# Two-layer block: gated recurrent heads, retention with convolution, and squared-ReLU MLPs

A Trainium2 kernel in Tile, and a series of changes to it. Each change is traced through the code, then its result is given.

The kernel runs a recurrent mixer with eight heads, an MLP, a second mixer of four retention heads and four convolution groups, and a second MLP over 1024 tokens of width 1024. Weight slabs are loaded on the sync queue, split into F32R high and low parts on the scalar and vector or GpSimd engines, and multiplied as three matmuls per product by `mm3`. Large SBUF tiles come from `Slots`, a first-in-first-out list of 50 tags with one buffer each; half-width scratch comes from the eight-buffer `tmp` ring, and PSUM is two tags of four banks. Deferred work is queued with `self.at` and runs inside `self.tick`, which `unit` calls twice, so side work is traced between matmul groups. The framework derives every semaphore from the traced order of reads and writes and releases a tile after its last traced access.

## The inputs

The reference program's inputs, by name, type and shape:

~~~text
x: float32 [1, 1024, 1024]
norm_mix: float32 [1, 1024]
norm_mlp: float32 [1, 1024]
norm_final: float32 [1024]
hgrn_w_in: float32 [1, 1024, 4096]
hgrn_lower_bound: float32 [1, 1024]
hgrn_out_norm: float32 [1, 1024]
hgrn_w_out: float32 [1, 1024, 1024]
attn_w_qkv: float32 [0, 1024, 9216]
attn_w_out: float32 [0, 1024, 1024]
mlp_w1: float32 [1, 1024, 4096]
mlp_w2: float32 [1, 4096, 1024]
norm1_g_2: float32 [1024]
w_in_2: float32 [1024, 3584]
conv_w_2: float32 [3, 512]
conv_norm_g_2: float32 [512]
ret_norm_g_2: float32 [512]
w_out_2: float32 [1024, 1024]
norm2_g_2: float32 [1024]
w_up_2: float32 [1024, 4096]
w_down_2: float32 [4096, 1024]
final_norm_g_2: float32 [1024]
~~~

## The kernel

This version passes the check below. Parts that the changes do not touch are left out, as marked.

~~~python
from collections import defaultdict, deque
from contextlib import ExitStack
import numpy as np
import concourse.bacc as bacc
import concourse.bass as bass
import concourse.tile as tile
from concourse import mybir
from concourse.bass_utils import run_bass_kernel_spmd
F32 = mybir.dt.float32
F32R = mybir.dt.float32r
I32 = mybir.dt.int32
U8 = mybir.dt.uint8
AF = mybir.ActivationFunctionType
ALU = mybir.AluOpType
MUL, ADD, SUB, MAX = ALU.mult, ALU.add, ALU.subtract, ALU.max
AX = mybir.AxisListType
P = 128
T = 1024
D = 1024
KT = 8
HALF = 512
NCH = 8
EPS = 1e-6
HEAD_SCALE = float(np.float32(128.0) ** np.float32(-0.5))
N_SLOTS = 50
N_TMP = 8
N_LOOK = 2
N_SLABS = 204
FIRST_MLP, SECOND_MLP = 40, 140
MLP_SLABS = 64
SCAN_AT = (0, 0, 2, 5, 7, 8, 10, 12, 15, 16, 21, 24)
RETENTION_AT = (2, 4, 5, 5, 13, 14)
CONV_NORM_AT = (2, 4, 5)
CONV_SPLIT_AT = (55, 56, 59, 59)
GATE_AT = (0, 1)
INPUT_AT = (0, 0, 1, 4, 1, 3)
W1_AT = (0, 3, 4, 4, 4, 4)
W2_FIRST_AT = (0, 0, 2, 2, 4, 4)
W2_AT = (5, 7, 9, 13, 12, 11)
LOAD_W_AT = (4, 3)
EIGHTH0_AT = (5, 12, 7, 15, 10, 17, 12, 15, 11, 17, 14, 18, 14, 18)
EIGHTH_AT = (15, 21, 13, 18, 20, 22, 21, 24, 22, 25, 25, 27, 26, 28)
HIDDEN_AT = (1, 0, 2)
RESIDUAL_AT = (5, 3)
TAIL_AT = (35, 37, 45, 43, 47, 49, 55, 55, 40, 48)
COMBINE_AT = (13, 18, 23, 23)
INPUT_BY = "GGVV"
# ... lines 48 to 51 left out
HIDDEN_BY = "GVVV"
EIGHTHS = (3, 0, 1, 2, 4, 5, 6)
STORED_SPLIT = ("one",)
B4 = (1, 4)
M_16, M_DIAG, M_N = 768, 896, 1152
C_IDENT, C_ONES = 0, 128
C_NMIX, C_NMLP, C_NFIN, C_LB, C_ONORM, C_N1, C_N2, C_FIN = (256 + 8 * i for i in range(8))
C_CW, C_CG, C_RG, C_ZETA, C_BLK = 320, 332, 336, 340, 344
C_N = 346
class Slots:
# ... lines 62 to 66 left out
    def get(self, name, dt=F32, shape=(P, T)):
        if not self.ready:
            raise RuntimeError(f"no slot is left for {name}")
        i = self.ready.popleft()
        self.count += 1
        t = self.pool.tile(list(shape), dt, tag=f"s{i}", name=f"{name}_{self.count}")
        self.where[id(t)] = (i, t, name)
        return t
    def put(self, *tiles):
        for t in tiles:
            self.ready.append(self.where.pop(id(t))[0])
class Kernel:
    def __init__(self, tc, ctx, x, w, consts, masks, tab, out):
# ... lines 80 to 83 left out
        cp = ctx.enter_context(tc.tile_pool(name="consts", bufs=1))
        self.cp = cp
        self.sm = ctx.enter_context(tc.tile_pool(name="small", bufs=2))
        self.tp = ctx.enter_context(tc.tile_pool(name="tmp", bufs=N_TMP))
        self.slots = Slots(ctx.enter_context(tc.tile_pool(name="slots", bufs=1)), N_SLOTS)
        self.acc = ctx.enter_context(tc.tile_pool(name="acc", bufs=4, space=bass.MemoryType.PSUM))
        self.ps2 = ctx.enter_context(tc.tile_pool(name="ps2", bufs=4, space=bass.MemoryType.PSUM))
# ... lines 91 to 93 left out
        self.stage = {}
        self.split = {}
        self.next_load = 0
        self.next_split = 0
        self.next_use = 0
        self.look = N_LOOK
        self.limit = FIRST_MLP
        self.dram = ctx.enter_context(tc.tile_pool(name="dram", bufs=1, space=bass.MemoryType.DRAM))
    def by(self, letters):
        return [{"G": self.nc.gpsimd, "V": self.nc.vector}[c] for c in letters]
    def nm(self, s):
        self.n += 1
        return f"{s}{self.n}"
    def tmp(self, shape=(P, HALF), dt=F32):
        return self.tp.tile(list(shape), dt, tag="tmp", name=self.nm("tmp"))
    def bank(self, shape=(P, HALF)):
        return self.ps2.tile(list(shape), F32, tag="ps2", name=self.nm("ps"))
    def accb(self):
        return self.acc.tile([P, HALF], F32, tag="acc", name=self.nm("acc"))
    def col(self, i, n=1):
        return self.cs[:, i:i + n]
    def at(self, delay, fn):
        self.plan[self.slot + delay].append(fn)
    def tick(self):
        while self.slot in self.plan:
            for fn in self.plan.pop(self.slot):
                fn()
        self.slot += 1
    def drain(self):
        while self.plan:
            self.tick()
    def load_next(self):
        i = self.next_load
        self.next_load += 1
        t = self.slots.get("w")
        self.nc.sync.dma_start(t, self.w_dram[i])
        self.stage[i] = t
    def load_to(self, n):
        while self.next_load < n:
            self.load_next()
    def split_next(self):
        i = self.next_split
        self.next_split += 1
        st = self.stage.pop(i)
        hi, lo = self.split[i] = (self.slots.get("hi", F32R), self.slots.get("lo", F32R))
        self.nc.scalar.copy(hi, st)
        self.low.tensor_tensor(lo, st, hi.bitcast(F32), op=SUB)
        self.slots.put(st)
    def split_of(self, src):
        hi = self.slots.get("hi", F32R)
        lo = self.slots.get("lo", F32R)
        self.nc.scalar.copy(hi, src)
        self.low.tensor_tensor(lo, src, hi.bitcast(F32), op=SUB)
        return hi, lo
    def use(self, n=1):
        i = self.next_use
        self.next_use += n
        while self.next_split < min(i + n, self.limit):
            self.split_next()
        for _ in range(self.next_split, min(i + max(n, self.look + 1), self.limit)):
            self.at(1, self.split_next)
        while self.next_load < min(i + max(n, self.look + 1) + 2, self.limit + 2):
            self.load_next()
        return [self.split.pop(j) for j in range(i, i + n)]
    def done(self, ws):
        for hi, lo in ws:
            self.slots.put(hi, lo)
    def mm3(self, ps, ah, al, bh, bl, start, stop):
        mm = self.nc.tensor.matmul
        mm(ps, lhsT=ah, rhs=bh, start=start, stop=False)
        mm(ps, lhsT=ah, rhs=bl, start=False, stop=False)
        mm(ps, lhsT=al, rhs=bh, start=False, stop=stop)
    def unit(self, w, src, half):
        hi, lo = w
        ps = self.accb()
        tk = slice(half * HALF, (half + 1) * HALF)
        for k in range(KT):
            xh, xl = src[k]
            c = slice(k * P, (k + 1) * P)
            self.mm3(ps, hi[:, c], lo[:, c], xh[:, tk], xl[:, tk], k == 0, k == KT - 1)
            if k == 3:
                self.tick()
        self.tick()
        return ps
    def unit_b(self, ws, src, pair, ps=None):
        if ps is None:
            ps = self.accb()
        for j in range(2):
            self.col_b(ws, src, 2 * pair + j, range(KT), ps[:, j * 256:(j + 1) * 256])
            self.tick()
        return ps
    def col_b(self, ws, src, t, ks, ps, ends=(0, KT - 1)):
        for k in ks:
            hi, lo = ws[k // 4]
            xh, xl = src[k]
            c = slice((k % 4) * 256, (k % 4 + 1) * 256)
            tk = slice(t * P, (t + 1) * P)
            self.mm3(ps, xh[:, tk], xl[:, tk], hi[:, c], lo[:, c], k == ends[0], k == ends[1])
    def rsqrt(self, ss, n, scale, square=False, engine=None):
        ve = engine or self.nc.vector
        ms = self.sm.tile([P, n], F32, tag=f"ms{n}", name=self.nm("ms"))
        z = self.sm.tile([P, n], F32, tag=f"z{n}", name=self.nm("z"), bufs=4)
        t = self.sm.tile([P, n], F32, tag=f"t{n}", name=self.nm("t"))
        dv = self.nc.vector
        dv.tensor_scalar(ms, ss, scale, EPS, op0=MUL, op1=ADD)
        dv.tensor_scalar(z.bitcast(I32), ms.bitcast(I32), -0.5, 1597463007.0, op0=MUL, op1=ADD)
        for _ in range(3):
            ve.tensor_tensor(t, z, z, op=MUL)
            if engine is None:
                ve.scalar_tensor_tensor(t, t, -0.5, ms, op0=MUL, op1=MUL)
                ve.scalar_tensor_tensor(z, t, 1.5, z, op0=ADD, op1=MUL)
            else:
                ve.tensor_tensor(t, t, ms, op=MUL)
                ve.tensor_scalar(t, t, -0.5, 1.5, op0=MUL, op1=ADD)
                ve.tensor_tensor(z, t, z, op=MUL)
        if square:
            ve.tensor_tensor(z, z, z, op=MUL)
        return z
    def square_in(self, xt, j, half, sqs, gain=1.0, engine=None, late=False):
        tk = slice(half * HALF, (half + 1) * HALF)
        if j == 0:
# ... lines 215 to 218 left out
        def add():
            (engine or self.nc.vector).tensor_tensor(sqs[:, tk], sqs[:, tk], s, op=ADD)
        return add if late else add()
    def split_x(self, xt, gain, u, half, late=False):
        tk = slice(half * HALF, (half + 1) * HALF)
        uh, ul = u
        self.nc.scalar.activation(uh[:, tk], xt[:, tk], AF.Copy, scale=gain)
        def low():
            self.nc.vector.scalar_tensor_tensor(ul[:, tk], xt[:, tk], gain, uh[:, tk].bitcast(F32), op0=MUL, op1=SUB)
        return low if late else low()
    def stats(self, sqs, chunks, ps=None):
        if ps is None:
            ps = self.bank()
        for c in chunks:
            t = slice(c * P, (c + 1) * P)
            self.nc.tensor.matmul(ps[:, c:c + 1], lhsT=sqs[:, t], rhs=self.col(C_ONES), start=True, stop=True)
        return ps
    def spread(self, z, n):
        b = self.tmp()
        bv = b.rearrange("p (c k) -> p c k", k=P)[:, :n]
        self.nc.vector.tensor_tensor(bv, self.ident[:, None, :].to_broadcast([P, n, P]),
                                     z[:, :, None].to_broadcast([P, n, P]), op=MUL)
        return b
    def turn(self, b, n=4):
        ps = self.bank()
        self.nc.tensor.matmul(ps[:, :n * P], lhsT=self.cs[:, C_ONES:C_ONES + P], rhs=b[:, :n * P], start=True, stop=True)
        return ps
    def norm_rows(self, sqs, half, rb, square=False, delay=2, then=None):
        ps = self.stats(sqs, range(4 * half, 4 * half + 4))
        z = self.rsqrt(ps[:, 4 * half:4 * half + 4], 4, 1.0 / D, square)
        b = self.spread(z, 4)
        def fin():
            pr = self.turn(b)
            self.nc.scalar.copy(rb[:, half * HALF:(half + 1) * HALF], pr)
            if then is not None:
                then()
        self.at(delay, fin)
        return z
    def hgrn_scan(self, h, qf, kr, f, v):
# ... lines 258 to 272 left out
        def queries(i, half, tot):
            b = B4[i]
            n = HALF // (4 * b)
            r = st[i, half] = S.get("r")
            rv = r[:, :768].rearrange("p (v n b) -> p v n b", v=6, b=b)
            g = slice(half * n, (half + 1) * n)
            qv = qf.rearrange("p (n j b) -> p j n b", j=4, b=b)[:, :, g]
            dv = tot.rearrange("p (n j) -> p j n", j=4)[:, :, g, None]
            if i == 0:
                ve.tensor_tensor(rv[:, 0:3], qv[:, 1:4], dv[:, 1:4], op=MUL)
            else:
                nc.scalar.copy(rv[:, 0:3], qv[:, 1:4])
            ve.tensor_tensor(rv[:, 3:5], rv[:, 1:3], dv[:, 1:3].to_broadcast([P, 2, n, b]), op=MUL)
            ve.tensor_tensor(rv[:, 5], rv[:, 4], dv[:, 1].to_broadcast([P, n, b]), op=MUL)
        def advance(i, half, tot):
            b = B4[i]
            n = HALF // (4 * b)
            r = st.pop((i, half))
            rv = r[:, :768].rearrange("p (v n b) -> p v n b", v=6, b=b)
            g = slice(half * n, (half + 1) * n)
            qv = qf.rearrange("p (n j b) -> p j n b", j=4, b=b)[:, :, g]
            d0 = tot.rearrange("p (n j) -> p j n", j=4)[:, 0:1, g, None].to_broadcast([P, 2, n, b])
            if i == 0:
                ve.tensor_tensor(qv[:, 0], qv[:, 0], d0[:, 0], op=MUL)
            ve.tensor_tensor(qv[:, 1], rv[:, 0], d0[:, 0], op=MUL)
            ve.tensor_tensor(qv[:, 2:4], rv[:, 3::2], d0, op=MUL)
            S.put(r)
        def scores(i):
            b = B4[i]
            ps = self.bank()[:, :384]
            pv = ps.rearrange("p (v x) -> p v x", v=6)
            for t in range(0, T, 32):
                rv = st[i, t // HALF][:, :768].rearrange("p (v x) -> p v x", v=6)
                r, c, x = t % P, t // P * 8, t % HALF // 4
                mm(pv[r:r + 32, :, c:c + 8], lhsT=kr[:, t:t + 32], rhs=rv[:, :, x:x + 8], start=True, stop=True)
            def keep():
                mask = self.masks[:, i * 384:(i + 1) * 384].rearrange("p (v m b) -> p v m b", v=6, b=b)
                pm = ps.rearrange("p (v m b) -> p v m b", v=6, b=b)
                av = ac.rearrange("p (m j b) -> p j m b", j=4, b=b)
                for j, v0, v1 in ((1, 0, 3), (2, 3, 5), (3, 5, 6)):
                    ve.copy_predicated(av[:, j:], mask[:, v0:v1], pm[:, v0:v1])
            return keep
        def totals(i, tot):
            b = B4[i]
            n = T // (4 * b)
            tv = tot.rearrange("p (n j) -> p n j", j=4)
            e = self.tmp()
            ev = e[:, :2 * n].rearrange("p (n j) -> p n j", j=2)
            new = st["tots"][:, st["off"]:st["off"] + n]
            st["off"] += n
            ve.tensor_tensor(ev[:, :, 1], tv[:, :, 2], tv[:, :, 3], op=MUL)
            ve.tensor_tensor(ev[:, :, 0], tv[:, :, 1], ev[:, :, 1], op=MUL)
            ve.tensor_tensor(new, tv[:, :, 0], ev[:, :, 0], op=MUL)
            return new, ev
        def keys(i, tot, ev):
            b = B4[i]
            n = T // (4 * b)
            tv = tot.rearrange("p (n j) -> p n j", j=4)
            kv = kr.rearrange("p (n j b) -> p n j b", j=4, b=b)
            nc.gpsimd.tensor_tensor(kv[:, :, 0:2], kv[:, :, 0:2], ev[:, :, :, None].to_broadcast([P, n, 2, b]), op=MUL)
            nc.gpsimd.tensor_tensor(kv[:, :, 2], kv[:, :, 2], tv[:, :, 3:4].to_broadcast([P, n, b]), op=MUL)
        def level0():
            for half in range(2):
                queries(0, half, f)
            st["d1"], st["e0"] = totals(0, f)
        def level1():
            keep = scores(0)
            keys(0, f, st["e0"])
            for half in range(2):
                advance(0, half, f)
                queries(1, half, st["d1"])
            keep()
            st["tot"], st["e1"] = totals(1, st["d1"])
            S.put(f)
        def level2():
            keep = scores(1)
            keys(1, st["d1"], st["e1"])
            for half in range(2):
                advance(1, half, st["d1"])
            keep()
        def level(b):
            n = T // (2 * b)
            ps = self.bank()
            qv = qf.rearrange("p (n two b) -> p n two b", two=2, b=b)
            kv = kr.rearrange("p (n two b) -> p n two b", two=2, b=b)
            if b == 16:
                pv = small(ps, lambda t: qv[:, t // (2 * b):(t + 32) // (2 * b), 1, :], 16)
                ve.copy_predicated(ac.rearrange("p (n two b) -> p n two b", two=2, b=b)[:, :, 1, :],
                                   self.masks[:, M_16:M_DIAG].rearrange("p (n b) -> p n b", b=b),
                                   pv.rearrange("p (n b) -> p n b", b=b))
            else:
                av = a.rearrange("p (n two b) -> p n two b", two=2, b=b)
                nb = P // (2 * b)
                for c in range(NCH):
                    for j in range(nb):
                        r = slice(2 * b * j, 2 * b * j + b)
                        mm(ps[r, c * b:(c + 1) * b], lhsT=kv[:, c * nb + j, 0, :], rhs=qv[:, c * nb + j, 1, :],
                           start=True, stop=True)
                for j in range(nb):
                    r = slice(2 * b * j, 2 * b * j + b)
                    nc.scalar.copy(av[r, j::nb, 1, :], ps[r, :NCH * b].rearrange("p (n b) -> p n b", b=b))
            tv = st["tot"].rearrange("p (n two) -> p n two", two=2)
            new = st["tots"][:, st["off"]:st["off"] + n]
            ve.tensor_tensor(new, tv[:, :, 0], tv[:, :, 1], op=MUL)
            nc.vector.tensor_tensor(kv[:, :, 0, :], kv[:, :, 0, :], tv[:, :, 1:2].to_broadcast([P, n, b]), op=MUL)
            nc.vector.tensor_tensor(qv[:, :, 1, :], qv[:, :, 1, :], tv[:, :, 0:1].to_broadcast([P, n, b]), op=MUL)
            st["off"] += n
            st["tot"] = new
            if b == 16:
                for r in range(0, P, 32):
                    nc.scalar.copy(a3[r:r + 32, :, r:r + 32], ac[r:r + 32].rearrange("p (c t) -> p c t", t=32))
# ... lines 384 to 391 left out
        def outs():
            st["o"] = self.outputs(a3, v, qf, st["s"])
            S.put(v, qf, st["s"])
            st["z"] = self.head_norm(st["o"])
        def scale():
            st["os"] = self.scaled_heads(*st["z"])
        def final():
# ... lines 399 to 406 left out
        for i, fn in enumerate((krt, states, outs, scale, final)):
            self.at(t[7 + i], fn)
    def transpose7(self, src, dst, scale):
        for g in range(2):
            n = 4 - g
# ... lines 412 to 450 left out
    def head_norm(self, banks):
        nc = self.nc
        ss = self.sm.tile([P, 8], F32, tag="ss8", name=self.nm("ss"))
        for g, ps in enumerate(banks):
            sq = self.tmp()
            nc.scalar.activation(sq, ps, AF.Square)
            nc.vector.tensor_reduce(ss[:, 4 * g:4 * g + 4], sq.rearrange("p (c v) -> p c v", v=P), axis=AX.X, op=ADD)
        return banks, self.rsqrt(ss, 8, 1.0 / 128, engine=nc.gpsimd)
    def scaled_heads(self, banks, z):
        nc = self.nc
        os_ = self.slots.get("os")
        for g, ps in enumerate(banks):
            for c in range(4):
                i = 4 * g + c
                nc.scalar.activation(os_[:, i * P:(i + 1) * P], ps[:, c * P:(c + 1) * P], AF.Copy,
                                     scale=z[:, i:i + 1])
        return os_
    def turn_heads(self, os_, on, gain):
        for g in range(2):
            ps = self.bank()
            for c in range(4):
                t = slice((4 * g + c) * P, (4 * g + c + 1) * P)
                self.nc.tensor.transpose(ps[:, c * P:(c + 1) * P], os_[:, t], self.ident)
            self.nc.scalar.activation(on[:, g * HALF:(g + 1) * HALF], ps, AF.Copy, scale=gain)
    def times_rb(self, ps, half):
        z = self.tmp()
        self.nc.vector.tensor_tensor(z, ps, self.rb[:, half * HALF:(half + 1) * HALF], op=MUL)
        return z
    def gate(self, ps, half, on, yh, yl, done=None):
# ... lines 480 to 484 left out
        def product():
            nc.vector.tensor_tensor(z, sg, on()[:, tk], op=MUL)
            nc.scalar.copy(yh[:, tk], z)
        def low():
            nc.vector.tensor_tensor(yl[:, tk], z, yh[:, tk].bitcast(F32), op=SUB)
            if done is not None:
                done()
# ... lines 492 to 500 left out
    def run(self):
        nc, S = self.nc, self.slots
        self.cs = self.cp.tile([P, C_N], F32, name="cs")
# ... lines 504 to 530 left out
        self.masks = self.cp.tile([P, M_N], U8, name="masks")
# ... lines 532 to 534 left out
        self.load_next()
        sm = self.cp
        lbx = self.col(C_LB, 8)
        e = sm.tile([P, 8], F32, name="lb_e")
        d = sm.tile([P, 8], F32, name="lb_d")
        self.lb = sm.tile([P, 8], F32, name="lb")
        self.omlb = sm.tile([P, 8], F32, name="omlb")
        self.c1 = sm.tile([P, 8], F32, name="c1")
        nc.vector.tensor_tensor(d, lbx, lbx, op=SUB)
        nc.scalar.activation(e, d, AF.Exp)
        self.a_bufs = [S.get("a") for _ in range(2)]
        self.ac = S.get("ac")
        u = [(S.get("uh", F32R), S.get("ul", F32R)) for _ in range(KT)]
        sqs = S.get("sqs")
        self.rb = S.get("rb")
        self.on = [None] * 8
        zs = [None, None]
        vs = [S.get("v"), S.get("v")]
# ... lines 553 to 580 left out
        self.unit_b(ws, u, 2, bp[0])
        self.col_b(ws, u, 6, range(KT), bp[1][:, :256])
        zs[0] = self.norm_rows(sqs, 0, self.rb, delay=0)
        for k in range(KT):
            self.square_in(x[k], k, 1, sqs, engine=nc.vector)
        for t in range(4):
            self.values1(banks[t], t, vs, zs[0])
        self.col_b(ws, u, 7, range(KT), bp[1][:, 256:])
        self.tick()
        self.blocks = sm.tile([P, P], F32R, name="blocks")
        def set_masks():
            copy = nc.scalar.copy
            for i in range(2):
                copy(self.masks[:, i * 384:(i + 1) * 384].rearrange("p (v c x) -> p v c x", v=6, x=8),
                     mf[:, i * 48:(i + 1) * 48].rearrange("p (v x) -> p v x", x=8)[:, :, None]
                     .to_broadcast([P, 6, NCH, 8]))
            copy(self.masks[:, M_16:M_DIAG].rearrange("p (c t) -> p c t", t=16),
                 mf[:, None, 96:112].to_broadcast([P, NCH, 16]))
            copy(self.masks[:, M_DIAG:].rearrange("p (c t) -> p c t", t=32),
                 mf[:, None, 112:144].to_broadcast([P, NCH, 32]))
            copy(self.blocks.rearrange("p (g f) -> p g f", g=2),
                 self.col(C_BLK, 2)[:, :, None].to_broadcast([P, 2, 64]))
            S.put(mf)
        self.at(2, set_masks)
        for a in (*self.a_bufs, self.ac[:, :512]):
            nc.gpsimd.memset(a, 0.0)
        def second_half():
            zs[1] = self.norm_rows(sqs, 1, self.rb, delay=1)
            for p in range(2):
                self.values(bp[p], 2 + p, vs, zs)
            S.put(*x, sqs)
        self.at(2, second_half)
        self.done(ws)
        for h in range(8):
            if h % 2 == 0 and h:
                vs = [S.get("v"), S.get("v")]
                ws = self.use(2)
                for p in range(4):
                    ps = self.unit_b(ws, u, p)
                    self.values(ps, p, vs, zs)
                self.done(ws)
            f, kr, qf = S.get("f"), S.get("kr"), S.get("qf")
            ws = self.use()
            for half in range(2):
                tk = slice(half * HALF, (half + 1) * HALF)
                ps = self.unit(ws[0], u, half)
                z = self.times_rb(ps, half)
                nc.scalar.activation(f[:, tk], z, AF.Sigmoid)
                nc.scalar.activation(kr[:, tk], z, AF.Sigmoid, scale=-1.0)
                nc.scalar.activation(f[:, tk], f[:, tk], AF.Identity, scale=self.omlb[:, h:h + 1],
                                     bias=self.lb[:, h:h + 1])
            self.done(ws)
            ws = self.use()
            for half in range(2):
                tk = slice(half * HALF, (half + 1) * HALF)
                ps = self.unit(ws[0], u, half)
                z = self.times_rb(ps, half)
                sg = self.tmp()
                nc.scalar.activation(sg, z, AF.Sigmoid)
                nc.vector.scalar_tensor_tensor(qf[:, tk], z, self.c1[:, h:h + 1], sg, op0=MUL, op1=MUL)
                if half == 1:
                    self.hgrn_scan(h, qf, kr, f, vs[h % 2])
            self.done(ws)
        y = []
        for j in range(8):
            ws = self.use()
            for half in range(2):
                ps = self.unit(ws[0], u, half)
                if half == 0:
                    y.append((S.get("yh", F32R), S.get("yl", F32R)))
                self.gate(ps, half, lambda j=j: self.on[j], *y[j],
                          done=(lambda j=j: S.put(self.on[j])) if half else None)
            self.done(ws)
        self.drain()
        S.put(*self.a_bufs, self.ac, self.rb)
        for a in u:
            S.put(*a)
        sp, us, rb = self.project(y, None, C_NMLP, True)
        self.gg = sm.tile([P, 8], F32, name="gg")
        nc.vector.tensor_tensor(self.gg, self.col(C_NFIN, 8), self.col(C_N1, 8), op=MUL)
        x, u, st = self.mlp(sp, us, rb, True)
        sp, us, rb = self.mixer2(x, u, st)
        self.mlp(sp, us, rb, False)
    PARTS = {"P1": ("A11", "B11"), "P2": ("A12", "B21"), "P3": ("S4", "B22"), "P4": ("A22", "T4"),
             "P5": ("S1", "T1"), "P6": ("S2", "T2"), "P7": ("S3", "T3")}
    def hilo(self, dst_hi, dst_lo, src):
        self.nc.scalar.copy(dst_hi, src)
        self.nc.vector.tensor_tensor(dst_lo, src, dst_hi.bitcast(F32), op=SUB)
    def expand(self, st, names, engines):
        S = self.slots
        H = HALF
# ... lines 672 to 687 left out
            def full():
                two("k_full", st["1"], ("A11", "A12"))
# ... lines 690 to 724 left out
        def drop():
            S.put(st["1"], st["2"])
        return dict(full=full, sums_f=sums_f, sums_g=sums_g, split_f=split_f, split_g=split_g,
                    single=single, drop=drop)
    HID = {"one": ("B11", "B11"), "full": ("B21", "B22"), "f": ("T1", "T2"), "g": ("T3", "T4")}
    STEPS = ("full", "sums_f", "sums_g", "single", "split_f", "split_g")
# ... lines 731 to 744 left out
        def before():
            st["1"], st["2"] = self.stage.pop(i), self.stage.pop(i + 1)
        self.expand_at(self.expand(st, "A", self.by(by)), offsets, before)
        return st
    ORDER = ("P1", "P2", "P3", "P5", "P6", "P7", "P4")
    W_FREE = {"P2": ("k_full",), "P6": ("k_f",), "P7": ("k_g",), "P4": ("k_one",)}
    B_FREE = {"P1": ("k_one",), "P3": ("k_full",), "P6": ("k_f",), "P4": ("k_g",)}
# ... lines 752 to 766 left out
    def project(self, y, x, gain, first):
# ... lines 768 to 770 left out
        sp = [self.dram.tile([P, T], F32, name=self.nm("xs"), tag=f"xs{j}") for j in range(KT)]
# ... lines 772 to 776 left out
        A, B = slice(0, HALF), slice(HALF, T)
        def scaled(j, st, name, tk=slice(0, T)):
            if name not in st:
                st[name] = S.get("us")
            nc.scalar.activation(st[name][:, tk], xs[j][:, tk], AF.Copy, scale=self.col(gain + j))
            if tk.stop == T:
                nc.sync.dma_start(sp[j], xs[j])
                S.put(xs[j])
        for kp in range(4):
            for j in (kp, kp + 4):
                if x is None:
                    xs[j] = S.get("x")
                    nc.sync.dma_start(xs[j], self.x_dram[j])
                else:
                    xs[j] = x[j]
                ws = self.use()
                for half in range(2):
                    tk = (A, B)[half]
                    ps = self.unit(ws[0], y, half)
                    if j == 7 and half == 1:
                        break
                    v.tensor_tensor(xs[j][:, tk], ps, xs[j][:, tk], op=ADD)
                    self.square_in(xs[j], n, half, sqs)
                    if kp == 3:
                        if j == 3 and half == 1:
                            self.at(0, lambda: scaled(3, us[3], "1"))
                        elif j == 7:
# ... lines 804 to 841 left out
        w["drop"]()
        rb = S.get("rb")
        self.rb_ready = False
        part = []
        def stats_a():
            part.append(self.stats(sqs, range(4)))
        def stats_b():
            ps = self.stats(sqs, range(4, NCH), part.pop())
            z = self.rsqrt(ps[:, :NCH], NCH, 1.0 / D)
            S.put(sqs)
            b = [self.spread(z[:, 4 * h:4 * h + 4], 4) for h in range(2)]
            def fin():
                for h in range(2):
                    nc.scalar.copy(rb[:, h * HALF:(h + 1) * HALF], self.turn(b[h]))
                self.rb_ready = True
            self.at(2, fin)
        def rest():
            u["split_g"]()
            u["drop"]()
        self.at(0, rest)
        self.at(2, stats_a)
        self.at(3, stats_b)
        return sp, us, rb
    def mlp(self, sp, us, rb, first):
        nc, S = self.nc, self.slots
        v, p = nc.vector, nc.gpsimd
        base = (SECOND_MLP, FIRST_MLP)[first]
        dram = lambda name, n: [self.dram.tile([P, T], F32, name=self.nm(name), tag=f"{name}{j}") for j in range(n)]
# ... lines 870 to 913 left out
        def hidden(i):
            st = {}
            last = i >= 14
            A, B = slice(0, HALF), slice(HALF, T)
            def sum_of(n, dst, a, b):
                engines[n].tensor_tensor(dst, a, b, op=SUB)
            def done(r, h):
                if last:
                    save(hid[2 * (i - 14) + r], h, st[r][:, h * HALF:(h + 1) * HALF])
                    if (r, h) in ((0, 1), (1, 0)):
                        self.at(HIDDEN_AT[2], lambda: S.put(st.pop(r)))
                elif (r, h) == (0, 0):
                    save(parts["one"][i // 2], i % 2, st[0][:, A])
                elif (r, h) == (1, 1):
                    self.at(HIDDEN_AT[0], first)
                elif (r, h) == (1, 0):
                    self.at(HIDDEN_AT[1], second)
            def save(to, c, src):
# ... lines 932 to 936 left out
                nc.scalar.copy(hi, src)
                def low():
                    v.tensor_tensor(lo, src, hi.bitcast(F32), op=SUB)
                    nc.sync.dma_start(to[0], hi.bitcast(F32))
                    nc.sync.dma_start(to[1], lo.bitcast(F32))
                self.at(HIDDEN_AT[2], low)
            def keep(name, src, halves):
                if len(parts[name][i]) == 1:
                    nc.sync.dma_start(parts[name][i][0], src)
                else:
                    for c in halves:
                        save(parts[name][i], c, src[:, c * HALF:(c + 1) * HALF])
# ... lines 949 to 960 left out
            def emit(r, h, ps, other):
# ... lines 962 to 966 left out
                def finish():
                    v.scalar_tensor_tensor(t, t, 0.0, rb[:, tk], op0=MAX, op1=MUL)
                    nc.scalar.activation(t, t, AF.Square)
                    done(r, h)
                waiting.append(finish)
                while self.rb_ready and waiting:
                    waiting.pop(0)()
            def out(name, ps):
# ... lines 975 to 1009 left out
        def sums(e, g):
# ... lines 1011 to 1013 left out
            A, B = slice(0, HALF), slice(HALF, T)
# ... lines 1015 to 1064 left out
    def combine(self, x, accs, g):
        S = self.slots
        v, p = self.nc.vector, self.nc.gpsimd
        a, b = accs[g]
        A, B = slice(0, HALF), slice(HALF, T)
# ... lines 1070 to 1128 left out
    def mlp_last(self, x, combine, tail):
# ... lines 1130 to 1133 left out
        for t0, n in ((0, 512), (512, 256), (768, 256)):
# ... lines 1135 to 1143 left out
            def stat(t0=t0, m=m, st=st):
# ... lines 1145 to 1150 left out
                st["b"] = self.spread(self.rsqrt(ps[:, :m], m, 1.0 / D), m)
            def turn(m=m, st=st):
                st["r"] = self.turn(st["b"], m)
            for i, j in enumerate((0, 4, 1, 5, 2, 6, 3, 7)):
                if t0 == 0 and i < 4:
                    steps[2 + i // 2][i % 2]()
                ps = self.tail_unit(tail, j, tk, n)
                nc.vector.tensor_tensor(x[j][:, tk], x[j][:, tk], ps, op=ADD)
                if i == 0:
                    nc.scalar.activation(sqs[:, tk], x[j][:, tk], AF.Square)
                else:
                    sq = st["sq"] = self.tmp((P, n))
                    nc.scalar.activation(sq, x[j][:, tk], AF.Square)
                    if i < 7:
                        nc.gpsimd.tensor_tensor(sqs[:, tk], sqs[:, tk], sq, op=ADD)
            self.at(1, stat)
            self.at(3, turn)
            for j in range(8):
                self.at(4 + j // 2, lambda j=j, store=store: store(j))
        self.drain()
    def mixer2(self, x, u, sqs):
        nc, S = self.nc, self.slots
        self.rb = rb = S.get("rb")
        rx = S.get("rx")
        cos, sin, dx = S.get("cos"), S.get("sin"), S.get("dx")
        zs = [None, None]
# ... lines 1177 to 1183 left out
        def rotate(half):
            tk = slice(half * HALF, (half + 1) * HALF)
            for t in (cos, sin):
                nc.vector.tensor_tensor(t[:, tk], t[:, tk], rb[:, tk], op=MUL)
        def norms():
            z1 = self.rsqrt(ps1[:, :NCH], NCH, 1.0 / D)
            ps = self.stats(sqs[1], range(NCH), self.accb())
            m = self.sm.tile([P, NCH], F32, tag="m", name=self.nm("m"))
            nc.vector.tensor_tensor(m, z1, z1, op=MUL)
            nc.vector.tensor_tensor(m, m, ps[:, :NCH], op=MUL)
            z = self.rsqrt(m, NCH, 1.0 / D)
            nc.vector.tensor_tensor(z, z, z1, op=MUL)
            S.put(*sqs)
            for half in range(2):
                c = slice(4 * half, 4 * half + 4)
                zs[half] = z[:, c]
                b[half] = (self.spread(z[:, c], 4), self.spread(z1[:, c], 4))
        def fin(half):
            tk = slice(half * HALF, (half + 1) * HALF)
            nc.scalar.copy(rb[:, tk], self.turn(b[half][0]))
            nc.scalar.copy(rx[:, tk], self.turn(b[half][1]))
            rotate(half)
            if half == 1:
                for j in range(KT):
                    self.at(2 + j, lambda j=j: normed(j))
        def normed(j):
            nc.vector.scalar_tensor_tensor(x[j], x[j], self.col(C_NFIN + j), rx, op0=MUL, op1=MUL)
            if j == KT - 1:
                S.put(rx)
        vs = [S.get("v") for _ in range(4)]
        self.look = 3
        ws = self.use(2)
        banks = [self.bank() for _ in range(4)]
        order = (0, 4, 1, 5, 2, 6, 3, 7)
        for k in order:
            for t in range(4):
                self.col_b(ws, u, t, (k,), banks[t][:, :256], (order[0], order[-1]))
            if k >= 4:
                self.tick()
        ps1 = self.stats(sqs[0], range(NCH), self.accb())
        self.at(0, norms)
        bp = [self.unit_b(ws, u, 2)]
# ... lines 1226 to 1238 left out
        for h in range(4):
            q, k = S.get("q"), S.get("k")
            for dst in (q, k):
                ws = self.use()
                for half in range(2):
# ... lines 1244 to 1250 left out
                    nc.vector.tensor_tensor(dst[:, tk], dst[:, tk], sw, op=ADD)
                    if dst is k and half == 1:
                        self.retention(h, q, k, vs[h], dx)
                self.done(ws)
        S.put(cos, sin)
        def split_y(j):
            t = y[j]
            hi, lo = y[j] = (S.get("hi", F32R), S.get("lo", F32R))
            nc.scalar.copy(hi, t)
            nc.gpsimd.tensor_tensor(lo, t, hi.bitcast(F32), op=SUB)
            S.put(t)
        for i in range(4):
            if i == 0:
                for n in range(4):
                    self.at(CONV_SPLIT_AT[n], lambda n=n: split_y(n))
            cc, yc = S.get("cc"), S.get("yc")
            for part in range(3):
                ws = self.use()
                for half in range(2):
                    tk = slice(half * HALF, (half + 1) * HALF)
                    ps = self.unit(ws[0], u, half)
                    if part == 0:
                        nc.vector.tensor_tensor(cc[:, tk], ps, rb[:, tk], op=MUL)
                    elif part == 1:
                        z = self.times_rb(ps, half)
                        nc.vector.tensor_tensor(cc[:, tk], cc[:, tk], z, op=MUL)
                        if half == 1:
                            w = lambda j: self.col(C_CW + 4 * j + i)
                            nc.scalar.activation(yc, cc, AF.Copy, scale=w(2))
                            nc.vector.scalar_tensor_tensor(yc[:, 1:], cc[:, :-1], w(1), yc[:, 1:], op0=MUL, op1=ADD)
                            nc.vector.scalar_tensor_tensor(yc[:, 2:], cc[:, :-2], w(0), yc[:, 2:], op0=MUL, op1=ADD)
                            S.put(cc)
                    else:
                        z = self.times_rb(ps, half)
                        nc.vector.tensor_tensor(yc[:, tk], yc[:, tk], z, op=MUL)
                        self.conv_norm(i, yc, half, y)
                self.done(ws)
        self.low = nc.gpsimd
        for j in range(4):
            ws = self.use()
            for half in range(2):
                ps = self.unit(ws[0], u, half)
                if half == 0:
                    y[4 + j] = (S.get("yh", F32R), S.get("yl", F32R))
                self.gate(ps, half, lambda j=j: on[j], *y[4 + j],
                          done=(lambda j=j: S.put(on[j])) if half else None)
            self.done(ws)
        self.drain()
        S.put(rb)
        for a in u:
            S.put(*a)
        self.low = nc.vector
        return self.project(y, x, C_N2, False)
    def conv_norm(self, i, yc, half, y):
        nc, S = self.nc, self.slots
        tk = slice(half * HALF, (half + 1) * HALF)
        A, B = slice(0, HALF), slice(HALF, T)
        n1, n2, n3 = S.get("n1"), S.get("n2", F32R), S.get("n3")
        sq, ms, hi, lo, z, t = n1[:, A], n1[:, B], n2[:, A], n2[:, B], n3[:, A], n3[:, B]
        dv = nc.vector
        nc.scalar.activation(sq, yc[:, tk], AF.Square)
        nc.scalar.copy(hi, sq)
        nc.gpsimd.tensor_tensor(lo, sq, hi.bitcast(F32), op=SUB)
        def stat():
            ps = self.bank()
            nc.tensor.matmul(ps, lhsT=self.blocks, rhs=hi, start=True, stop=False)
            nc.tensor.matmul(ps, lhsT=self.blocks, rhs=lo, start=False, stop=True)
            dv.tensor_scalar(ms, ps, 1.0 / 64, EPS, op0=MUL, op1=ADD)
            dv.tensor_scalar(z.bitcast(I32), ms.bitcast(I32), -0.5, 1597463007.0, op0=MUL, op1=ADD)
            nc.vector.tensor_tensor(t, z, z, op=MUL)
            nc.vector.tensor_tensor(t, t, ms, op=MUL)
            nc.vector.tensor_scalar(t, t, -0.5, 1.5, op0=MUL, op1=ADD)
            nc.vector.tensor_tensor(z, t, z, op=MUL)
        def step():
            dv.tensor_tensor(t, z, z, op=MUL)
            dv.scalar_tensor_tensor(t, t, -0.5, ms, op0=MUL, op1=MUL)
            dv.scalar_tensor_tensor(z, t, 1.5, z, op0=ADD, op1=MUL)
        def fin():
            step()
            S.put(n2)
            dv.scalar_tensor_tensor(yc[:, tk], z, self.col(C_CG + i), yc[:, tk], op0=MUL, op1=MUL)
            S.put(n1, n3)
            y[i] = yc
        self.at(CONV_NORM_AT[0], stat)
        self.at(CONV_NORM_AT[1], step)
        self.at(CONV_NORM_AT[2], fin)
    def retention(self, h, q, k, v, dx):
# ... lines 1338 to 1341 left out
        def scores():
            a = st["a"] = S.get("a")
            dm = dx[:, h * P:(h + 1) * P]
            for g in range(2):
                ps = self.bank()
                for c in range(4):
                    t = slice((4 * g + c) * P, (4 * g + c + 1) * P)
                    nc.tensor.matmul(ps[:, c * P:(c + 1) * P], lhsT=k[:, t], rhs=q[:, t], start=True, stop=True)
                nc.vector.tensor_tensor(a[:, g * HALF:(g + 1) * HALF].rearrange("p (c t) -> p c t", t=P),
                                        ps.rearrange("p (c t) -> p c t", t=P),
                                        dm[:, None, :].to_broadcast([P, 4, P]), op=MUL)
            xi = dx[:, 512 + h * P:512 + (h + 1) * P]
            nc.vector.tensor_tensor(q.rearrange("p (c t) -> p c t", t=P), q.rearrange("p (c t) -> p c t", t=P),
                                    xi[:, None, :].to_broadcast([P, NCH, P]), op=MUL)
            if h == 3:
                S.put(dx)
# ... lines 1358 to 1365 left out
        def outs():
            o = self.outputs(st["a"].rearrange("p (c t) -> p c t", t=P), v, q, st["s"])
            S.put(v, q, st["s"], st["a"])
            st["z"] = self.head_norm(o)
        def scale():
            st["os"] = self.scaled_heads(*st["z"])
        def final():
# ... lines 1373 to 1408 left out
def slabs(w):
    return w.reshape(8, P, -1, P).transpose(2, 1, 0, 3).reshape(-1, P, 1024)
def slabs2(w):
    return w.reshape(2, 4, P, -1, 256).transpose(3, 0, 2, 1, 4).reshape(-1, P, 1024)
def kernel(**inputs):
# ... lines 1414 to 1423 left out
    def mlp(w1, w2):
        w2 = w2.reshape(8, 2, 2, P, 2, 2, 2, P)
        return list(slabs(w1)) + list(w2[[*EIGHTHS, 7]].transpose(0, 5, 4, 3, 2, 6, 1, 7).reshape(32, P, 1024))
# ... lines 1427 to 1450 left out
    for name, v in (("x", xt), ("w", w), ("consts", consts), ("masks", masks), ("tab", tab)):
        v = np.ascontiguousarray(v)
        arrays[f"in_{name}"] = v
        args.append(nc.dram_tensor(f"in_{name}", v.shape, mybir.dt.from_np(v.dtype), kind="ExternalInput").ap())
    args.append(nc.dram_tensor("out_y", (KT, P, T), F32, kind="ExternalOutput").ap())
# ... lines 1456 to 1463 left out
~~~

## The check

Each version is built for the chip and then run in the instruction-level simulator with its race detector on. The run must end, and the outputs must be finite and agree with the reference within bounds. A version can fail by a data race (a PSUM bank conflict among them), a semaphore race, a deadlock, NaN or inf, wrong values, a read of memory that it has not written, or a refusal by the build. The simulator fills memory that was never written with NaN and refuses most reads of bytes that still belong to an earlier tile. Tile gives a tile its slot at its first write; tiles of one tag take their slots in the order in which the code first writes them, while other ready work may be reordered; a deadlock over slots is found when the kernel is built.

## Change 1, to the kernel above

This one passes the check and is taken as given; a later change starts from it.

~~~diff
--- before.py
+++ after.py
@@ -31,7 +31,7 @@
 SCAN_AT = (0, 0, 2, 5, 7, 8, 10, 12, 15, 16, 21, 24)
 RETENTION_AT = (2, 4, 5, 5, 13, 14)
 CONV_NORM_AT = (2, 4, 5)
-CONV_SPLIT_AT = (55, 56, 59, 59)
+CONV_SPLIT_AT = (50, 52, 54, 56)
 GATE_AT = (0, 1)
 INPUT_AT = (0, 0, 1, 4, 1, 3)
 W1_AT = (0, 3, 4, 4, 4, 4)
@@ -97,6 +97,7 @@
         self.next_split = 0
         self.next_use = 0
         self.look = N_LOOK
+        self.apart = 0
         self.limit = FIRST_MLP
         self.dram = ctx.enter_context(tc.tile_pool(name="dram", bufs=1, space=bass.MemoryType.DRAM))
     def by(self, letters):
@@ -131,14 +132,19 @@
     def load_to(self, n):
         while self.next_load < n:
             self.load_next()
-    def split_next(self):
+    def split_next(self, apart=0):
         i = self.next_split
         self.next_split += 1
         st = self.stage.pop(i)
         hi, lo = self.split[i] = (self.slots.get("hi", F32R), self.slots.get("lo", F32R))
         self.nc.scalar.copy(hi, st)
-        self.low.tensor_tensor(lo, st, hi.bitcast(F32), op=SUB)
-        self.slots.put(st)
+        def low():
+            self.low.tensor_tensor(lo, st, hi.bitcast(F32), op=SUB)
+            self.slots.put(st)
+        if apart:
+            self.at(apart, low)
+        else:
+            low()
     def split_of(self, src):
         hi = self.slots.get("hi", F32R)
         lo = self.slots.get("lo", F32R)
@@ -337,18 +343,18 @@
             st["d1"], st["e0"] = totals(0, f)
         def level1():
             keep = scores(0)
-            keys(0, f, st["e0"])
             for half in range(2):
                 advance(0, half, f)
                 queries(1, half, st["d1"])
+            keys(0, f, st["e0"])
             keep()
             st["tot"], st["e1"] = totals(1, st["d1"])
             S.put(f)
         def level2():
             keep = scores(1)
-            keys(1, st["d1"], st["e1"])
             for half in range(2):
                 advance(1, half, st["d1"])
+            keys(1, st["d1"], st["e1"])
             keep()
         def level(b):
             n = T // (2 * b)
@@ -460,10 +466,9 @@
         nc = self.nc
         os_ = self.slots.get("os")
         for g, ps in enumerate(banks):
-            for c in range(4):
-                i = 4 * g + c
-                nc.scalar.activation(os_[:, i * P:(i + 1) * P], ps[:, c * P:(c + 1) * P], AF.Copy,
-                                     scale=z[:, i:i + 1])
+            nc.vector.tensor_tensor(os_[:, g * HALF:(g + 1) * HALF].rearrange("p (c v) -> p c v", v=P),
+                                    ps.rearrange("p (c v) -> p c v", v=P),
+                                    z[:, 4 * g:4 * g + 4, None].to_broadcast([P, 4, P]), op=MUL)
         return os_
     def turn_heads(self, os_, on, gain):
         for g in range(2):
@@ -543,7 +548,7 @@
         nc.vector.tensor_tensor(d, lbx, lbx, op=SUB)
         nc.scalar.activation(e, d, AF.Exp)
         self.a_bufs = [S.get("a") for _ in range(2)]
-        self.ac = S.get("ac")
+        self.ac = sm.tile([P, HALF], F32, name="ac")
         u = [(S.get("uh", F32R), S.get("ul", F32R)) for _ in range(KT)]
         sqs = S.get("sqs")
         self.rb = S.get("rb")
@@ -602,7 +607,7 @@
                  self.col(C_BLK, 2)[:, :, None].to_broadcast([P, 2, 64]))
             S.put(mf)
         self.at(2, set_masks)
-        for a in (*self.a_bufs, self.ac[:, :512]):
+        for a in (*self.a_bufs, self.ac):
             nc.gpsimd.memset(a, 0.0)
         def second_half():
             zs[1] = self.norm_rows(sqs, 1, self.rb, delay=1)
@@ -652,10 +657,10 @@
                           done=(lambda j=j: S.put(self.on[j])) if half else None)
             self.done(ws)
         self.drain()
-        S.put(*self.a_bufs, self.ac, self.rb)
+        S.put(*self.a_bufs, self.rb)
         for a in u:
             S.put(*a)
-        sp, us, rb = self.project(y, None, C_NMLP, True)
+        sp, us, rb = self.project(y, self.x_dram, C_NMLP, True)
         self.gg = sm.tile([P, 8], F32, name="gg")
         nc.vector.tensor_tensor(self.gg, self.col(C_NFIN, 8), self.col(C_N1, 8), op=MUL)
         x, u, st = self.mlp(sp, us, rb, True)
@@ -784,11 +789,8 @@
                 S.put(xs[j])
         for kp in range(4):
             for j in (kp, kp + 4):
-                if x is None:
-                    xs[j] = S.get("x")
-                    nc.sync.dma_start(xs[j], self.x_dram[j])
-                else:
-                    xs[j] = x[j]
+                xs[j] = S.get("x")
+                nc.sync.dma_start(xs[j], x[j])
                 ws = self.use()
                 for half in range(2):
                     tk = (A, B)[half]
@@ -1208,8 +1210,11 @@
                     self.at(2 + j, lambda j=j: normed(j))
         def normed(j):
             nc.vector.scalar_tensor_tensor(x[j], x[j], self.col(C_NFIN + j), rx, op0=MUL, op1=MUL)
+            nc.sync.dma_start(xn[j], x[j])
+            S.put(x[j])
             if j == KT - 1:
                 S.put(rx)
+        xn = [self.dram.tile([P, T], F32, name=self.nm("xn"), tag=f"xn{j}") for j in range(KT)]
         vs = [S.get("v") for _ in range(4)]
         self.look = 3
         ws = self.use(2)
@@ -1257,8 +1262,10 @@
             t = y[j]
             hi, lo = y[j] = (S.get("hi", F32R), S.get("lo", F32R))
             nc.scalar.copy(hi, t)
-            nc.gpsimd.tensor_tensor(lo, t, hi.bitcast(F32), op=SUB)
-            S.put(t)
+            def low():
+                nc.vector.tensor_tensor(lo, t, hi.bitcast(F32), op=SUB)
+                S.put(t)
+            self.at(1, low)
         for i in range(4):
             if i == 0:
                 for n in range(4):
@@ -1285,7 +1292,7 @@
                         nc.vector.tensor_tensor(yc[:, tk], yc[:, tk], z, op=MUL)
                         self.conv_norm(i, yc, half, y)
                 self.done(ws)
-        self.low = nc.gpsimd
+        self.apart = 1
         for j in range(4):
             ws = self.use()
             for half in range(2):
@@ -1296,11 +1303,11 @@
                           done=(lambda j=j: S.put(on[j])) if half else None)
             self.done(ws)
         self.drain()
+        self.apart = 0
         S.put(rb)
         for a in u:
             S.put(*a)
-        self.low = nc.vector
-        return self.project(y, x, C_N2, False)
+        return self.project(y, xn, C_N2, False)
     def conv_norm(self, i, yc, half, y):
         nc, S = self.nc, self.slots
         tk = slice(half * HALF, (half + 1) * HALF)
~~~

## Change 2, on top of change 1

~~~diff
--- before.py
+++ after.py
@@ -157,7 +157,7 @@
         while self.next_split < min(i + n, self.limit):
             self.split_next()
         for _ in range(self.next_split, min(i + max(n, self.look + 1), self.limit)):
-            self.at(1, self.split_next)
+            self.at(1, lambda: self.split_next(self.apart))
         while self.next_load < min(i + max(n, self.look + 1) + 2, self.limit + 2):
             self.load_next()
         return [self.split.pop(j) for j in range(i, i + n)]
@@ -335,8 +335,8 @@
             n = T // (4 * b)
             tv = tot.rearrange("p (n j) -> p n j", j=4)
             kv = kr.rearrange("p (n j b) -> p n j b", j=4, b=b)
-            nc.gpsimd.tensor_tensor(kv[:, :, 0:2], kv[:, :, 0:2], ev[:, :, :, None].to_broadcast([P, n, 2, b]), op=MUL)
-            nc.gpsimd.tensor_tensor(kv[:, :, 2], kv[:, :, 2], tv[:, :, 3:4].to_broadcast([P, n, b]), op=MUL)
+            ve.tensor_tensor(kv[:, :, 0:2], kv[:, :, 0:2], ev[:, :, :, None].to_broadcast([P, n, 2, b]), op=MUL)
+            ve.tensor_tensor(kv[:, :, 2], kv[:, :, 2], tv[:, :, 3:4].to_broadcast([P, n, b]), op=MUL)
         def level0():
             for half in range(2):
                 queries(0, half, f)
~~~

The change passes `self.apart` to each `split_next` that `use` queues, so that `lo` can be written a tick after `hi`, and moves both products of `keys` from `nc.gpsimd` to `ve`. Two things are to be checked: whether every deferred `low` is issued before the first matmul that reads its `lo`, and whether `kr` is scaled after `scores` has read it and before the next level does.

`self.apart` is 1 only from the gate loop of `mixer2` until after its `self.drain()`; with 0, `split_next` calls `low()` at once. Inside the loop `use()` queues a split with `self.at(1, ...)`, which runs in the second tick after it, and that split queues `low` for the third tick. One slab is two `unit` calls of two ticks, four in all. With `self.look = N_LOOK`, which is 2, the queued slab is `i + 2`, which is used two slabs or 8 ticks later.

A split that `use` makes directly passes no argument, so its `low` is immediate. `self.drain()` runs every `low` still queued before `project` begins. Each `lo` is thus written in the trace before any matmul that names it, and `S.put(st)` moves with the read of `st`.

`scores(0)` issues its matmuls on `kr` first in `level1`. `keys` then writes `kv[:, :, 0:2]` and `kv[:, :, 2]`, disjoint columns, from SBUF operands only. `scores(1)` opens `level2`. The traced order read, write, read is unchanged, and the framework puts the waits between TensorE and `ve`.

Verdict: it passes the check.

Result: the version passed the check.

## Change 3, on top of change 2

~~~diff
--- before.py
+++ after.py
@@ -169,7 +169,7 @@
         mm(ps, lhsT=ah, rhs=bh, start=start, stop=False)
         mm(ps, lhsT=ah, rhs=bl, start=False, stop=False)
         mm(ps, lhsT=al, rhs=bh, start=False, stop=stop)
-    def unit(self, w, src, half):
+    def unit(self, w, src, half, end=True):
         hi, lo = w
         ps = self.accb()
         tk = slice(half * HALF, (half + 1) * HALF)
@@ -179,7 +179,8 @@
             self.mm3(ps, hi[:, c], lo[:, c], xh[:, tk], xl[:, tk], k == 0, k == KT - 1)
             if k == 3:
                 self.tick()
-        self.tick()
+        if end:
+            self.tick()
         return ps
     def unit_b(self, ws, src, pair, ps=None):
         if ps is None:
@@ -628,20 +629,23 @@
             ws = self.use()
             for half in range(2):
                 tk = slice(half * HALF, (half + 1) * HALF)
-                ps = self.unit(ws[0], u, half)
+                ps = self.unit(ws[0], u, half, False)
                 z = self.times_rb(ps, half)
                 nc.scalar.activation(f[:, tk], z, AF.Sigmoid)
                 nc.scalar.activation(kr[:, tk], z, AF.Sigmoid, scale=-1.0)
                 nc.scalar.activation(f[:, tk], f[:, tk], AF.Identity, scale=self.omlb[:, h:h + 1],
                                      bias=self.lb[:, h:h + 1])
+                if h:
+                    self.tick()
             self.done(ws)
             ws = self.use()
             for half in range(2):
                 tk = slice(half * HALF, (half + 1) * HALF)
-                ps = self.unit(ws[0], u, half)
+                ps = self.unit(ws[0], u, half, False)
                 z = self.times_rb(ps, half)
                 sg = self.tmp()
                 nc.scalar.activation(sg, z, AF.Sigmoid)
+                self.tick()
                 nc.vector.scalar_tensor_tensor(qf[:, tk], z, self.c1[:, h:h + 1], sg, op0=MUL, op1=MUL)
                 if half == 1:
                     self.hgrn_scan(h, qf, kr, f, vs[h % 2])
~~~

The change moves the closing tick of `unit` behind the activations in the two per-head projection loops, and leaves it out of the first loop when `h` is 0. Two things are to be checked: whether `z` and `sg` keep their `tmp` slots across the moved tick until `qf` is written, and whether `fin` has written each half of `rb` before `times_rb` reads it at `h` equal to 0.

In the second loop `z` and `sg` occupy two of the eight `tmp` buffers while the moved tick runs. The framework frees a tile only after its last traced reader, here the `scalar_tensor_tensor` into `qf[:, tk]`. That product needs `z`, `self.c1` and `sg` and takes no `tmp` tile, so a tile that wants their buffers waits for it and nothing is overwritten.

`fin` for the first half of `rb` is queued with `delay=0` and runs in the `self.tick()` after `self.col_b(ws, u, 7, ...)`, so columns 0 to 511 are written. Call the slot after that tick s. `self.at(2, second_half)` places `second_half` in the tick of s+2, and its `delay=1` places the second `fin` in the tick of s+3.

At `h` equal to 0, `self.unit(ws[0], u, half, False)` ticks only at `k == 3`, and `if h:` skips the other tick. Half 0 runs tick s and half 1 runs tick s+1. `times_rb(ps, 1)` then reads `self.rb[:, 512:1024]` before even `second_half` has run. No earlier write of those columns exists to wait for, so the multiplication reads unwritten bytes of `rb`.

Verdict: it reads memory that it has not written, or goes out of bounds.

Result: the version read memory that it had not written, or went out of bounds.

~~~text
RuntimeError: Attempt to read data for sbuf tensor rb_34_146 (id: 47) accessed memory that's uninitialized
~~~

## Change 4, on top of change 2

~~~diff
--- before.py
+++ after.py
@@ -245,6 +245,24 @@
         self.nc.vector.tensor_tensor(bv, self.ident[:, None, :].to_broadcast([P, n, P]),
                                      z[:, :, None].to_broadcast([P, n, P]), op=MUL)
         return b
+    def spread2(self, z, n=4):
+        zh = self.sm.tile([P, n], F32R, tag=f"zh{n}", name=self.nm("zh"))
+        zl = self.sm.tile([P, n], F32, tag=f"zl{n}", name=self.nm("zl"))
+        self.nc.scalar.copy(zh, z)
+        self.nc.vector.tensor_tensor(zl, z, zh.bitcast(F32), op=SUB)
+        out = []
+        for part in (zh.bitcast(F32), zl):
+            b = self.tmp(dt=F32R)
+            bv = b.rearrange("p (c k) -> p c k", k=P)[:, :n]
+            self.nc.vector.tensor_tensor(bv, self.ident[:, None, :].to_broadcast([P, n, P]),
+                                         part[:, :, None].to_broadcast([P, n, P]), op=MUL)
+            out.append(b)
+        return out
+    def turn2(self, b):
+        ps = self.bank()
+        for n, part in enumerate(b):
+            self.nc.tensor.matmul(ps, lhsT=self.ones, rhs=part, start=n == 0, stop=n == 1)
+        return ps
     def turn(self, b, n=4):
         ps = self.bank()
         self.nc.tensor.matmul(ps[:, :n * P], lhsT=self.cs[:, C_ONES:C_ONES + P], rhs=b[:, :n * P], start=True, stop=True)
@@ -346,15 +364,14 @@
             for half in range(2):
                 advance(0, half, f)
                 queries(1, half, st["d1"])
-            keys(0, f, st["e0"])
             keep()
             st["tot"], st["e1"] = totals(1, st["d1"])
             S.put(f)
         def level2():
             keep = scores(1)
+            keys(1, st["d1"], st["e1"])
             for half in range(2):
                 advance(1, half, st["d1"])
-            keys(1, st["d1"], st["e1"])
             keep()
         def level(b):
             n = T // (2 * b)
@@ -593,8 +610,10 @@
         self.col_b(ws, u, 7, range(KT), bp[1][:, 256:])
         self.tick()
         self.blocks = sm.tile([P, P], F32R, name="blocks")
+        self.ones = sm.tile([P, P], F32R, name="ones")
         def set_masks():
             copy = nc.scalar.copy
+            copy(self.ones, self.cs[:, C_ONES:C_ONES + P])
             for i in range(2):
                 copy(self.masks[:, i * 384:(i + 1) * 384].rearrange("p (v c x) -> p v c x", v=6, x=8),
                      mf[:, i * 48:(i + 1) * 48].rearrange("p (v x) -> p v x", x=8)[:, :, None]
@@ -851,10 +870,10 @@
             ps = self.stats(sqs, range(4, NCH), part.pop())
             z = self.rsqrt(ps[:, :NCH], NCH, 1.0 / D)
             S.put(sqs)
-            b = [self.spread(z[:, 4 * h:4 * h + 4], 4) for h in range(2)]
+            b = [self.spread2(z[:, 4 * h:4 * h + 4]) for h in range(2)]
             def fin():
                 for h in range(2):
-                    nc.scalar.copy(rb[:, h * HALF:(h + 1) * HALF], self.turn(b[h]))
+                    nc.scalar.copy(rb[:, h * HALF:(h + 1) * HALF], self.turn2(b[h]))
                 self.rb_ready = True
             self.at(2, fin)
         def rest():
@@ -1164,7 +1183,8 @@
                     sq = st["sq"] = self.tmp((P, n))
                     nc.scalar.activation(sq, x[j][:, tk], AF.Square)
                     if i < 7:
-                        nc.gpsimd.tensor_tensor(sqs[:, tk], sqs[:, tk], sq, op=ADD)
+                        e = nc.vector if i == 6 and tk.stop == T else nc.gpsimd
+                        e.tensor_tensor(sqs[:, tk], sqs[:, tk], sq, op=ADD)
             self.at(1, stat)
             self.at(3, turn)
             for j in range(8):
@@ -1199,11 +1219,11 @@
             for half in range(2):
                 c = slice(4 * half, 4 * half + 4)
                 zs[half] = z[:, c]
-                b[half] = (self.spread(z[:, c], 4), self.spread(z1[:, c], 4))
+                b[half] = (self.spread2(z[:, c]), self.spread2(z1[:, c]))
         def fin(half):
             tk = slice(half * HALF, (half + 1) * HALF)
-            nc.scalar.copy(rb[:, tk], self.turn(b[half][0]))
-            nc.scalar.copy(rx[:, tk], self.turn(b[half][1]))
+            nc.scalar.copy(rb[:, tk], self.turn2(b[half][0]))
+            nc.scalar.copy(rx[:, tk], self.turn2(b[half][1]))
             rotate(half)
             if half == 1:
                 for j in range(KT):
~~~

The change adds `spread2` and `turn2`, which broadcast row scales as two F32R parts, removes `keys(0, ...)` from `level1`, moves `keys(1, ...)` ahead of `advance`, and shifts one tail addition to the vector engine. Two things are to be checked: whether the eight `tmp` tiles held from `norms` to `fin` leave the ring able to advance, and whether `kr` carries every decay factor that `scores(1)` and later levels need.

`norms` calls `spread2` four times, and each call takes two `tmp` tiles: eight, equal to `N_TMP`. Their readers are the `turn2` matmuls in `fin`. `turn2` takes a PSUM bank, and `fin` and `rotate` write `rb`, `rx`, `cos` and `sin`; none takes a `tmp` tile. A ninth tile waits for a `turn2`, and no printed line makes that `turn2` wait for the ninth, so the ring advances as far as the printed lines show.

In a group of four positions, `totals(0, f)` forms `ev[:, :, 1]` as f2·f3 and `ev[:, :, 0]` as f1·f2·f3. `keys(0, f, st["e0"])` was the line that multiplied keys 0 and 1 by these and key 2 by f3. With it gone, nothing reads `st["e0"]` after `totals`.

`scores(1)` then multiplies unscaled `kr` columns with queries that carry only their own side's decay. The score of query 4 with key 0 lacks f1·f2·f3. `keys(1, ...)` and `level(b)` apply totals of whole groups, so the factor never returns, and every pair in different groups whose key is not the last of its group is misweighted. Moving `keys(1, ...)` before `advance` is harmless, because it writes `kr` and `advance` writes `qf`. The output values are wrong.

Verdict: it gives wrong values.

Result: the version gave wrong values.

~~~text
output 0 (1, 1024, 1024): relative error 4.754e-01 (under 2e-2 is asked for); farthest at (0, 100, 615): 0.8391067385673523 for -2.5371320247650146
~~~

## Change 5, on top of change 2

~~~diff
--- before.py
+++ after.py
@@ -1292,7 +1292,7 @@
                         nc.vector.tensor_tensor(yc[:, tk], yc[:, tk], z, op=MUL)
                         self.conv_norm(i, yc, half, y)
                 self.done(ws)
-        self.apart = 1
+        self.low = nc.gpsimd
         for j in range(4):
             ws = self.use()
             for half in range(2):
@@ -1303,11 +1303,11 @@
                           done=(lambda j=j: S.put(on[j])) if half else None)
             self.done(ws)
         self.drain()
-        self.apart = 0
         S.put(rb)
         for a in u:
             S.put(*a)
-        return self.project(y, xn, C_N2, False)
+        self.low = nc.vector
+        return self.project(y, x, C_N2, False)
     def conv_norm(self, i, yc, half, y):
         nc, S = self.nc, self.slots
         tk = slice(half * HALF, (half + 1) * HALF)
~~~

The change replaces the `self.apart` setting around the gate loop of `mixer2` with `self.low = nc.gpsimd`, and passes `x` instead of `xn` to the closing `project`. Two things are to be checked: whether each `x[j]` still owns its slot when `project` copies it into `xs[j]`, and whether each `lo` written through `self.low` is complete before the matmuls in `unit` read it.

`normed(j)` stores `x[j]` to `xn[j]` and calls `S.put(x[j])`; the calls follow `fin(1)` by two to nine ticks. `project` then runs `xs[j] = S.get("x")` and `nc.sync.dma_start(xs[j], x[j])`, and its argument is now the SBUF tile. That load is the last traced access of `x[j]`, and each tag has `bufs=1`, so the tile keeps its slot until the load although `ready` owns the index.

At least 20 of the 50 slots are then held by `u`, `rb`, `cos`, `sin` and `dx`, so the eight indices come up within 38 `get` calls and weight tiles are among those that draw them, since each slab takes three, `w`, `hi` and `lo`. Their first writes wait for `x[j]`. The unit that needs such a slab stalls, and the ordered first writes of the `acc` tag stall every unit behind it. The convolution loop makes 68 more `get` calls, so the slot that `xs[j]` draws last belonged to that stalled work. The load waits for the slot, the slot for the units, the units for the weight, and the weight for the load.

`self.low` places no fault: with `self.apart` at 0, `low()` is traced at once after `hi`, and the matmuls wait for the GpSimd write.

Verdict: it deadlocks.

Result: the version deadlocked.

~~~text
DeadlockException: Deadlock detected!
Tile w_953_11819 (needed by I-11820, InstDMACopy from kernel.py::130) is waiting for a slot of tag 's42' of pool 'slots' (bufs=1); all of that tag's slots are held by x_584_8420.
Tile lo_950_11777 (needed by I-11779, InstTensorTensor from kernel.py::142) is waiting for a slot of tag 's47' of pool 'slots' (bufs=1); all of that tag's slots are held by x_596_8483.
Tile hi_954_11846 (needed by I-11848, InstTensorCopy from kernel.py::140) is waiting for a slot of tag 's13' of pool 'slots' (bufs=1); all of that tag's slots are held by x_597_8485.
If the tiles on a line above must be live at the same time, raise bufs= for their tag or give some of them another tag.
  line 1463, in kernel: with tile.TileContext(nc) as tc, ExitStack() as ctx:
~~~
